# A change to a kernel

A Trainium2 kernel in raw Bass. Each change is traced through the code before it is run; then its result is given, and at the end why.

## The inputs

From the reference program:

~~~python
D_MODEL = 1024
BATCH = 1
SEQ = 512
DEPTH = 2
DIL_GROUPS = ((128, 1), (512, 4), (2048, 16))
N_GROUPS = 3
A_HEADS = 8
A_HEAD_DIM = 64
A_WIDTH = N_GROUPS * A_HEADS * A_HEAD_DIM
A_OUT = A_HEADS * A_HEAD_DIM
ROT_DIM = A_HEAD_DIM // 4
ROPE_THETA = 500000.0
ATT_BLOCK = 128
NEG_INF = -1e30
R_HEADS = 4
R_KEY_DIM = 128
R_VAL_DIM = 256
R_QK = R_HEADS * R_KEY_DIM
R_V = R_HEADS * R_VAL_DIM
R_CHUNK = 128
R_ROT_BASE = 10000.0
D_FF = 4 * D_MODEL
NORM_EPS = 1e-6
_SIZES = (A_WIDTH, A_WIDTH, A_WIDTH, R_QK, R_QK, R_V, R_V, D_MODEL, D_MODEL)
D_IN = sum(_SIZES)
SPLIT_POINTS = tuple(sum(_SIZES[:i + 1]) for i in range(len(_SIZES) - 1))
kernel_name = "dilated_attn_retention_gated_hybrid"
_drawn_inputs = setup_inputs
def setup_inputs(seed: int = 0) -> dict:
    key = jax.random.key(seed)
    ks = jax.random.split(key, 10)
    f32 = jnp.float32
    def w(k, shape, fan_in):
        return jax.random.normal(k, shape, f32) * (fan_in ** -0.5)
    def gain(k, shape):
        return 1.0 + 0.05 * jax.random.normal(k, shape, f32)
    return {
        "x": jax.random.normal(ks[0], (BATCH, SEQ, D_MODEL), f32),
        "mix_norm": gain(ks[1], (DEPTH, D_MODEL)),
        "w_in": w(ks[2], (DEPTH, D_MODEL, D_IN), D_MODEL),
        "w_a": w(ks[3], (DEPTH, A_OUT, D_MODEL), A_OUT),
        "w_b": w(ks[4], (DEPTH, R_V, D_MODEL), R_V),
        "w_o": w(ks[5], (DEPTH, D_MODEL, D_MODEL), D_MODEL),
        "ffn_norm": gain(ks[6], (DEPTH, D_MODEL)),
        "w_up": w(ks[7], (DEPTH, D_MODEL, D_FF), D_MODEL),
        "w_down": w(ks[8], (DEPTH, D_FF, D_MODEL), D_FF),
        "final_norm": gain(ks[9], (D_MODEL,)),
    }
def setup_inputs(seed=0):
    import zlib
    import numpy as np
    out = dict(_drawn_inputs(seed))
    spreads = {}
    factors = {}
    for name, (base, spread) in spreads.items():
        noise = np.random.default_rng([zlib.crc32(name.encode()), seed]).standard_normal(out[name].shape)
        drawn = base * np.exp(spread * noise) if base else spread * noise
        out[name] = __import__('jax').numpy.asarray(drawn.astype(out[name].dtype))
    for name, factor in factors.items():
        out[name] = (out[name] * factor).astype(out[name].dtype)
    return out
~~~

## The kernel

This version passes the check below. Parts that the changes do not touch are left out, as marked.

~~~python
from contextlib import ExitStack
import concourse.bass as bass
from concourse import mybir
P = 128
F32 = mybir.dt.float32
F32R = mybir.dt.float32r
BF16 = mybir.dt.bfloat16
ALU = mybir.AluOpType
ACT = mybir.ActivationFunctionType
EPS = 1e-6
HALVES = (slice(0, 1024), slice(1024, 2048))
SHUFFLE = [(i + 8 if i < 8 else i - 8) if i < 16 else i for i in range(32)]
UNIT_CREDIT = 4
MM_CREDIT = 4
BANK_CREDIT = 1
WARM = 14
def trunk(nc, a):
    S = a["x"].shape[1]
    D = a["x"].shape[2]
    DEPTH = a["w_in"].shape[0]
    KT = D // P
    TB = S // P
    FF = a["w_up"].shape[2]
    GROUPS, PAIRS = 3, 4
    DH = 64
    A_W = GROUPS * PAIRS * P
    HEADS = 2 * PAIRS
    RH, RV = 4, 256
    AW = PAIRS * P
    KA = AW // P
    CH = FF // D
# ... lines 32 to 36 left out
    V_U, P_U, G_U, O_U, M_U = 2, 6, 4, 2, 8
# ... lines 38 to 41 left out
    M0 = O0 + 2 * O_U
    LU = M0 + CH * M_U
    LQ = LU - P0
    with ExitStack() as ctx:
# ... lines 46 to 49 left out
        def sem(name):
            return ctx.enter_context(nc.semaphore(name))
        ident = sb("ident", [P, P], F32)
        ones = sb("ones", [P, P], F32)
        inv_d = sb("inv_d", [P, 1], F32)
        gains = sb("gains", [P, 2 * DEPTH + 1, KT], F32)
        gain = sb("gain", [P, 2, KT], F32)
        std = sb("std", [P, TB], F32)
        rstd = sb("rstd", [P, 2 * TB], F32)
        eps = sb("eps", [P, 1], F32)
# ... lines 60 to 129 left out
        u_hi, u_lo = z_hi, z_lo
# ... lines 131 to 134 left out
        ssum = at("N", "ssum", [P, S], F32)
        sq = at("N", "sq", [P, 2, S], F32)
        diag = at("N", "diag", [P, TB, P], F32)
        hn = at("N", "hn", [P, 2, S], F32)
        relu = at("N", "relu", [P, 2, S], F32)
        relu2 = at("N", "relu2", [P, 2, S], F32)
        x_nat = at("X", "x_nat", [P, TB, D], F32)
        stage = at("Y", "stage", [P, TB, D], F32)
        for k_, v_ in top.items():
            assert v_ <= nc.sbuf_usable_end, (k_, v_, nc.sbuf_usable_end)
        pj = [ps(f"pj{i}", S) for i in range(2)]
        sc = ps("sc", 2 * S)
        pt = ps("pt", 2 * S)
        yo = ps("yo", S)
        rb = ps("rb", S)
        sigR = [qkR[:, 0, :], prob[:, 0, :]]
        sqR = [qkR[:, 1, :], prob[:, 1, :]]
# ... lines 152 to 158 stand in the diff
        ident_in = sem("ident_in")
        tables_in = sem("tables_in")
        tables_done = sem("tables_done")
        const_set = sem("const_set")
        X_PIECES = ((0, 1), (1, 2), (2, 4), (4, 6), (6, 8))
        x_in = [sem(f"x_in{i}") for i in range(len(X_PIECES))]
        first_in = [sem(f"first_in{i}") for i in range(2)]
        first_hi = sem("first_hi")
        first_lo = sem("first_lo")
        x_spilled = sem("x_spilled")
        x_back = sem("x_back")
# ... lines 170 to 177 left out
        bank_free = [sem(f"bank_free{i}") for i in range(2)]
        sq_done = sem("sq_done")
        sum_done = sem("sum_done")
        mean_done = sem("mean_done")
        std_done = sem("std_done")
        rstd_done = sem("rstd_done")
# ... lines 184 to 190 left out
        hn_done = sem("hn_done")
# ... lines 192 to 238 left out
        ret_scaled = sem("ret_scaled")
        z_done = sem("z_done")
        g_sigmoid = sem("g_sigmoid")
        silu_done = sem("silu_done")
        gate_sigmoid = sem("gate_sigmoid")
        relu_scaled = sem("relu_scaled")
        split_hi = sem("split_hi")
        split_done = sem("split_done")
        merged = sem("merged")
        m_hi_done = sem("m_hi_done")
        m_ready = sem("m_ready")
# ... lines 250 to 255 stand in the diff
        st0 = [sum(S - P * i for i in range(j)) for j in range(TB)]
        ST_ORDER = (0, 1, 2, 3)
        ST_BANK = (0, 0, 0, S - P)
        def score_bank(j):
            return (sc, pt)[j % 2]
        def keys(side, j):
            return slice(2 * P, 4 * P) if side else slice(0 if j >= 1 else P, 2 * P)
        def by_residue(v):
            return v.rearrange("p (m r) -> p r m", r=4)
        block = ctx.enter_context(nc.Block())
        w_in_t = a["w_in"].rearrange("l (k p) (t c) -> l p k t c", p=P, c=P)
# ... lines 267 to 279 left out
        def _(sp):
            def x_piece(i):
                c = slice(X_PIECES[i][0] * P, X_PIECES[i][1] * P)
                sp.dma_start(x_nat[:, :, c], a["x"].rearrange("b (t p) d -> p (b t) d", p=P)[:, :, c]).then_inc(x_in[i], 16)
            x_piece(0)
            def load(n, halves, opens=None):
                for i, (dst, src) in enumerate(halves):
# ... lines 287 to 289 left out
                    sp.dma_start(dst, src).then_inc(landed[i], 16)
# ... lines 291 to 302 left out
            for l in range(0, DEPTH):
                def value_weights(g):
                    for u in range(V_U):
                        d = raw[:].rearrange("p (k c) -> p k c", k=4)
                        n = l * LU + V0 + g * V_U + u
# ... lines 308 to 322 left out
                def residues_of_rstd():
                    sp.wait_ge(rstd_done, l + 1)
                    sp.dma_start(rstd_scratch.rearrange("(b p) c -> p b c", p=P), rstd[:, 0:TB].unsqueeze(2),
                                 allow_slow_non_contiguous=True).then_inc(rstd_sent, 16)
                    sp.wait_ge(rstd_sent, l * 16 + 16)
                    sp.dma_start(rstd[:, TB:2 * TB], rstd_scratch.rearrange("(p r) c -> p (r c)", r=TB)).then_inc(rstd_res, 16)
# ... lines 329 to 347 left out
                def last_two(i):
                    n = l * LU + P0 + i * P_U
# ... lines 350 to 360 left out
                def spread_rows(J):
# ... lines 362 to 365 left out
                    for hh in range(2):
                        src = by_head[hh].unsqueeze(0).to_broadcast([DH, 2, S])
                        sp.dma_start(spread_share[hh * DH:(hh + 1) * DH], src).then_inc(share_in, 16)
# ... lines 369 to 406 left out
            for b in range(TB):
                for i in range(2):
                    c = slice(i * S, (i + 1) * S)
                    sp.wait_ge(f_staged[i], b + 1)
                    sp.dma_start(out_v[b][:, c], stage[:, b, c]).then_inc(out_done, 16)
            sp.wait_ge(out_done, 16 * 2 * TB)
        @block.scalar
        def _(act):
            nc.scalar.dma_start(ident[:], a["ident"]).then_inc(ident_in, 16)
# ... lines 416 to 430 left out
            def square(J, k):
                if k >= 2:
                    act.wait_ge(sum_done, J * (KT - 1) + max(k - 2, 1))
                nc.scalar.activation(sq[:, k % 2, :], x[:, k, :], ACT.Square).then_inc(sq_done, 1)
            def split(J, k):
                act.wait_ge(hn_done, J * KT + k + 1)
                nc.scalar.copy(h_hi[:, k, :], hn[:, k % 2, :]).then_inc(h_hi_done, 1)
# ... lines 438 to 442 left out
            def rms(i):
                act.wait_ge(mean_done, i + 1)
                nc.scalar.activation(std[:], rb[:, 0:TB], ACT.Sqrt, bias=eps[:]).then_inc(std_done, 1)
# ... lines 446 to 476 left out
            for l in range(0, DEPTH):
# ... lines 478 to 491 left out
                def rot_in(i, u, o):
                    t = 2 * u + o
                    act.wait_ge(mm_done, (l * LU + P0 + i * P_U + u) * 2 + o + 1 + MM_CREDIT)
                    act.wait_ge(rot_out, (l * PAIRS + i) * 8 + t + 1)
                    if u < GROUPS:
                        nc.scalar.copy(rot[:], pj[o][:]).then_inc(bank_free[o], 1)
                    else:
                        nc.scalar.copy(rot[:], pj[o][:])
                        nc.scalar.copy(swp[0:64, :], pj[o][64:128, :])
                        nc.scalar.copy(swp[64:128, :], pj[o][0:64, :]).then_inc(bank_free[o], 1)
                def exp(J, j):
                    for hh in range(2):
                        for side in range(2):
                            act.wait_ge(att_masked, (J * 4 + j) * 4 + 2 * hh + side + 1)
                            c, at_ = keys(side, j), side * TB + j
                            nc.scalar.activation(probs[j % 2][:, hh, c], probs[j % 2][:, hh, c], ACT.Exp, scale=-1.0,
                                                 bias=stats[:, at_, 0, hh:hh + 1],
                                                 accum_out=stats[:, at_, 1, hh:hh + 1]).then_inc(att_exp, 1)
# ... lines 510 to 521 left out
                def rows_copy(J):
                    act.wait_ge(rows_turned, J + 1)
                    nc.scalar.copy(rows, yo[0:2 * 2 * TB, 0:P]).then_inc(rows_out, 1)
                def vR_out(i, o):
                    act.wait_ge(mm_done, (l * LU + P0 + i * P_U + 4) * 2 + o + 1 + MM_CREDIT)
                    if o == 0:
                        act.wait_ge(ret_mm, (l * PAIRS + i) * 2 + 1 + 1)
                    for half in range(2):
                        b = 2 * o + half
                        dst = vR_hi[:, b, :] if b < TB - 1 else vR_last[:]
                        mm = nc.scalar.activation(dst, pj[o][:, half * RV:(half + 1) * RV], ACT.Copy,
                                                  scale=rstd[:, b:b + 1])
                    mm.then_inc(vr_hi, 1)
# ... lines 535 to 542 left out
                def ret_square(J, e):
                    act.wait_ge(ret_out, J * 2 + e + 1)
                    nc.scalar.activation(sqR[e], rb[:], ACT.Square).then_inc(ret_sq, 1)
                def gate_sig(i, o):
                    act.wait_ge(bank_free[o], banks(l, P0, P_U, i, 6) + BANK_CREDIT)
# ... lines 548 to 551 left out
                def ret_root(J):
                    act.wait_ge(ret_mean, J + 1)
                    nc.scalar.activation(root, rb[:], ACT.Sqrt, bias=eps[:], scale=1.0 / RV).then_inc(ret_std, 1)
# ... lines 555 to 602 left out
                last = l * PAIRS + PAIRS - 1
                ret_square(last, 0)
                gate_sig(PAIRS - 1, 1)
                share_power(last)
                ret_square(last, 1)
                ret_hi(last)
                def split_z(ks):
                    for k in ks:
                        nc.scalar.copy(z_hi[:, k, :], z[:, k, :]).then_inc(split_hi, 1)
                def gate(p, u, o):
                    act.wait_ge(bank_free[o], l * LQ + G0 - P0 + p * G_U + u + 1 + BANK_CREDIT)
# ... lines 614 to 621 left out
                ret_root(last)
                rows_copy(last)
# ... lines 624 to 640 left out
                def added(u, o, count):
                    act.wait_ge(bank_free[o], count + BANK_CREDIT)
                for u in range(4):
                    ahead(l, O0, O_U, 0, u)
                    for o in range(2):
                        added(u, o, l * LQ + O0 - P0 + u + 1)
                        square(2 * l + 1, 2 * u + o)
                        split(2 * l + 1, 2 * u + o)
                def relu_out(c, u, o):
                    act.wait_ge(mm_done, (l * LU + M0 + c * M_U + u) * 2 + o + 1 + MM_CREDIT)
                    nc.scalar.activation(relu[:, o, :], pj[o][:], ACT.Relu).then_inc(bank_free[o], 1)
                def u_split(c, u, o):
                    t = 2 * u + o if u < 8 else 8 + o
                    act.wait_ge(relu2_done, (l * CH + c) * 8 + t + 1)
                    nc.scalar.copy(u_hi[:, t % 8, :], relu2[:, o, :]).then_inc(u_hi_done, 1)
                def up(c, u):
                    ahead(l, M0, M_U, c, u)
                    for o in range(2):
                        relu_out(c, u, o)
                        u_split(c, u, o)
                ahead(l, M0, M_U, 0, 0)
                relu_out(0, 0, 0)
                relu_out(0, 0, 1)
                u_split(0, 0, 0)
                u_split(0, 0, 1)
                for c in range(0, CH - 1):
                    for u in (1, 2, 3):
                        up(c, u)
                    for u in (4, 5, 6, 7):
                        ahead(l, M0, M_U, c, u)
# ... lines 671 to 689 stand in the diff
            nc.gpsimd.memset(inv_d[:], 1.0 / D).then_inc(const_set, 1)
            nc.gpsimd.memset(eps[:], EPS).then_inc(const_set, 1)
            nc.gpsimd.memset(shares[:], 0.0).then_inc(const_set, 1)
            for l in range(0, DEPTH):
                for i in range(0, PAIRS):
                    J = l * PAIRS + i
                    q = l * LQ + i * P_U
                    for u in range(4):
                        for o in range(2):
                            pool.wait_ge(bank_free[o], q + u + 1 + BANK_CREDIT)
                            pool.wait_ge(rot_out, J * 8 + 2 * u + o + 1)
                            pool.wait_ge(tables_done, l + 1)
                            nc.gpsimd.tensor_tensor(rcos[:], rot[:], cosA if u < 3 else cosR,
                                                    ALU.mult).then_inc(rot_cos, 1)
        @block.vector
        def _(dve):
            for s in bank_free:
                dve.sem_inc(s, BANK_CREDIT)
# ... lines 708 to 719 left out
            def lo(n, s):
                for i in range(2):
                    lo_half(n, s, i)
            def scale(J, k, g):
                if k >= 2:
                    dve.wait_ge(h_ready, J * KT + k - 1)
                nc.vector.tensor_scalar(hn[:, k % 2, :], x[:, k, :], g[:, k:k + 1], None,
                                        ALU.mult).then_inc(hn_done, 1)
            def add_square(J, k):
                dve.wait_ge(sq_done, J * KT + k + 1)
                if k > 1:
                    dve.wait_ge(sum_done, J * (KT - 1) + k - 1)
                nc.vector.tensor_tensor(ssum[:], sq[:, 0, :] if k == 1 else ssum[:], sq[:, k % 2, :],
                                        ALU.add).then_inc(sum_done, 1)
            def split(J, k):
                dve.wait_ge(h_hi_done, J * KT + k + 1)
                nc.vector.tensor_tensor(h_lo[:, k, :], hn[:, k % 2, :], h_hi[:, k, :],
                                        ALU.subtract).then_inc(h_ready, 1)
            def scale_and_split(J, k, g):
                scale(J, k, g)
# ... lines 740 to 742 left out
            def scale_in_place(J, k, g):
                dve.wait_ge(sq_done, J * KT + k + 1)
                nc.vector.tensor_scalar(x[:, k, :], x[:, k, :], g[:, k:k + 1], None, ALU.mult).then_inc(hn_done, 1)
            def rms(i):
                dve.wait_ge(std_done, i + 1)
                nc.vector.reciprocal(rstd[:, 0:TB], std[:]).then_inc(rstd_done, 1)
                dve.wait_ge(rstd_done, i + 1)
            def rms_diag(l):
                for b in range(TB):
                    mm = nc.vector.tensor_scalar(diag[:, b, :], ident[:], rstd[:, b:b + 1], None, ALU.mult)
                mm.then_inc(diag_done, 1)
            def rms_spread(l):
                dve.wait_ge(spread_done, l + 1)
                nc.vector.tensor_copy(rstd_all[:], rb[:]).then_inc(rstd_all_done, 1)
                dve.wait_ge(rstd_all_done, 2 * l + 1)
            def rms_squared(l):
                dve.wait_ge(total_done, l + 1)
                nc.vector.tensor_scalar(rstd_all[:], rb[:], 1.0 / D, EPS, ALU.mult, ALU.add).then_inc(mean_sq, 1)
                dve.wait_ge(mean_sq, l + 1)
                nc.vector.reciprocal(rstd_all[:], rstd_all[:]).then_inc(rstd_all_done, 1)
                dve.wait_ge(rstd_all_done, 2 * l + 2)
            def x_scale(k):
                dve.wait_ge(x_init, k + 1)
                scale(0, k, gains[:, 0, :])
# ... lines 767 to 793 left out
            for l in range(0, DEPTH):
                nc.vector.tensor_scalar(gain[:].rearrange("p w k -> p (w k)"),
                                        gains[:, l * 2 + 1:l * 2 + 3, :].rearrange("p w k -> p (w k)"), 1.0, None,
                                        ALU.mult).then_inc(gain_set, 1)
# ... lines 798 to 802 left out
                for g in range(GROUPS):
                    if g > 0:
                        lo(l * LU + V0 + g * V_U + 2, 0)
                    for b in range(TB):
                        if b < TB - 1:
                            dve.wait_ge(v_done, (l * GROUPS + g) * (TB - 1) + b + 1)
                        else:
                            dve.wait_ge(mm_done, (l * LU + V0 + g * V_U + 2) * 2 + MM_CREDIT)
                        at_ = b if g == 0 else TB + b
                        if g == 1 and b == 0:
                            dve.wait_ge(rstd_res, l * 16 + 16)
                        nc.vector.tensor_scalar(vA[:, b, g * AW:(g + 1) * AW], vbanks[g][b],
                                                rstd[:, at_:at_ + 1], None, ALU.mult).then_inc(v_out, 1)
# ... lines 816 to 819 left out
                for i in range(4):
                    mm = nc.vector.tensor_tensor(tables[:, i, :], tables[:, i, :], rstd_all[:], ALU.mult)
                mm.then_inc(tables_done, 1)
                def rotary(i, u, o):
                    t = 2 * u + o
                    J = l * PAIRS + i
                    dve.wait_ge(bank_free[o], l * LQ + i * P_U + u + 1 + BANK_CREDIT)
# ... lines 827 to 832 left out
                    nc.vector.tensor_tensor(swp[:], swp[:], sinA if u < GROUPS else sinR,
                                            ALU.mult).then_inc(rot_sin, 1)
                    dve.wait_ge(rot_sin, J * 8 + t + 1)
                    dve.wait_ge(rot_cos, J * 8 + t + 1)
                    if u == 0:
                        nc.vector.tensor_tensor(qk[:, t, :], rcos[:], swp[:], ALU.add).then_inc(rot_out, 1)
                    elif u < GROUPS:
                        nc.vector.tensor_tensor(qk[:, t, :].rearrange("p (r m) -> p r m", r=4),
                                                by_residue(rcos[:]), by_residue(swp[:]),
                                                ALU.add).then_inc(rot_out, 1)
                    else:
                        nc.vector.tensor_tensor(qkR[:, o, :], rcos[:], swp[:], ALU.add).then_inc(rot_out, 1)
                def masked(J, j):
# ... lines 846 to 851 left out
                    for hh in range(2):
                        for side in range(2):
                            c, at_ = keys(side, j), side * TB + j
                            nc.vector.tensor_tensor_reduce(
# ... lines 856 to 858 left out
                                accum_out=stats[:, at_, 0, hh:hh + 1]).then_inc(att_masked, 1)
                def u_copy(J, jj):
# ... lines 861 to 866 left out
                    nc.vector.tensor_scalar(to, own, 1.0, None, ALU.mult).then_inc(u_out, 1)
                    to = by_residue(U[:, 1, :])[:, 2 * jj:2 * jj + 2]
                    nc.vector.tensor_scalar(to, by_res, 1.0, None, ALU.mult).then_inc(u_out, 1)
# ... lines 870 to 876 left out
                def shares_end(J):
                    own, res = stats[:, 0:TB], other[:]
                    dve.wait_ge(share_exp, J + 1)
                    nc.vector.tensor_tensor(own[:, :, 1, :], share[:, :, 0, :], own[:, :, 1, :], ALU.mult).then_inc(share_step, 1)
                    nc.vector.tensor_tensor(res[:, :, 1, :], share[:, :, 1, :], res[:, :, 1, :], ALU.mult).then_inc(share_step, 1)
                    dve.wait_ge(share_step, J * 4 + 2)
                    nc.vector.tensor_tensor(least[:], own[:, :, 1, :], res[:, :, 1, :], ALU.add).then_inc(share_step, 1)
                    dve.wait_ge(share_step, J * 4 + 3)
                    nc.vector.reciprocal(least[:], least[:]).then_inc(share_step, 1)
                    dve.wait_ge(share_step, J * 4 + 4)
                    nc.vector.tensor_tensor(share, share, least[:].unsqueeze(2).to_broadcast([P, TB, 2, 2]),
                                            ALU.mult).then_inc(share_done, 1)
                def y_of(i):
                    return y[:, i, :]
                def y_sum(i):
# ... lines 892 to 894 left out
                    for side in range(2):
                        nc.vector.tensor_tensor(U[:, side, :], U[:, side, :], spread_share[:, side, :],
                                                ALU.mult).then_inc(u_scaled, 1)
                    dve.wait_ge(u_scaled, J * 2 + 2)
                    nc.vector.tensor_tensor(y_of(i), U[:, 0, :], U[:, 1, :], ALU.add).then_inc(y_done, 1)
                def st_decayed(J, j):
# ... lines 901 to 905 left out
                    nc.vector.tensor_tensor(dst, rb[:, ST_BANK[j]:ST_BANK[j] + w], decay[:, 0:w], ALU.mult).then_inc(st_out, 1)
# ... lines 907 to 916 left out
                def vR_low(i, o):
                    J = l * PAIRS + i
                    dve.wait_ge(vr_hi, J * 2 + o + 1)
                    for half in range(2):
                        b = 2 * o + half
                        if b < TB - 1:
                            mm = nc.vector.scalar_tensor_tensor(
                                out=vR_lo[:, b, :], in0=pj[o][:, half * RV:(half + 1) * RV], scalar=rstd[:, b:b + 1],
                                in1=vR_hi[:, b, :], op0=ALU.mult, op1=ALU.subtract)
                    mm.then_inc(bank_free[o], 1)
                def z_of(i, e):
                    return z[:, 2 * i + e, :]
                def ret_copy(i, e):
                    dve.wait_ge(ret_mm, (l * PAIRS + i) * 2 + e + 1 + 2)
                    nc.vector.tensor_scalar(z_of(i, e), rb[:], 1.0, None, ALU.mult).then_inc(ret_out, 1)
                def gate_scale(i, o):
                    dve.wait_ge(mm_done, (l * LU + P0 + i * P_U + 5) * 2 + o + 1 + MM_CREDIT)
                    nc.vector.tensor_tensor(silu[:, o, :], pj[o][:], rstd_all[:], ALU.mult).then_inc(bank_free[o], 1)
                def silu_gate(J, o):
                    dve.wait_ge(g_sigmoid, J * 2 + o + 1)
                    nc.vector.tensor_tensor(silu[:, o, :], silu[:, o, :], sigR[o], ALU.mult).then_inc(silu_done, 1)
                def ret_add(J):
                    dve.wait_ge(ret_sq, J * 2 + 2)
                    nc.vector.tensor_tensor(sqR[0], sqR[1], sqR[0], ALU.add).then_inc(ret_sum, 1)
# ... lines 941 to 943 left out
                def ret_inverse(J):
                    dve.wait_ge(ret_std, J + 1 + 1)
                    nc.vector.reciprocal(root, root).then_inc(ret_rstd, 1)
                def ret_scale(i, e):
# ... lines 948 to 951 left out
                    nc.vector.tensor_tensor(silu[:, e, :], silu[:, e, :], root, ALU.mult).then_inc(ret_scaled, 1)
                    dve.wait_ge(ret_scaled, J * 2 + e + 1)
                    nc.vector.tensor_tensor(z_of(i, e), z_of(i, e), silu[:, e, :], ALU.mult).then_inc(z_done, 1)
# ... lines 955 to 994 left out
                for i in range(0, PAIRS - 1):
# ... lines 996 to 1006 left out
                    lo(n + 9, 1)
# ... lines 1008 to 1011 left out
                def split_z(ks):
                    for k in ks:
# ... lines 1014 to 1020 left out
                def gate(p, u, o):
                    dve.wait_ge(mm_done, (l * LU + G0 + p * G_U + u) * 2 + o + 1 + MM_CREDIT)
                    dve.wait_ge(m_ready, (l * 4 + p) * 2 + o + 1)
                    nc.vector.tensor_tensor((sA, sB)[u][:, o, :], pj[o][:], rstd_all[:],
                                            ALU.mult).then_inc(bank_free[o], 1)
                def merge(p):
                    J = l * 4 + p
                    n = l * LU + G0 + p * G_U
                    q = l * LQ + G0 - P0 + p * G_U
                    for u, dst in ((2, sB), (3, sA)):
                        for o in range(2):
# ... lines 1032 to 1035 left out
                            nc.vector.tensor_tensor(dst[:, o, :], pj[o][:], dst[:, o, :],
                                                    ALU.mult).then_inc(bank_free[o], 1)
                        if u == 2:
                            lo(n + 4, 0)
                    for o in range(2):
                        dve.wait_ge(bank_free[o], q + 4 + BANK_CREDIT)
                        nc.vector.tensor_tensor(sA[:, o, :], sA[:, o, :], sB[:, o, :], ALU.add).then_inc(merged, 1)
                    for o in range(2):
                        at_ = 2 * p + o
                        mh, ml = m_hi[:, at_, :], m_lo[:, at_, :]
                        dve.wait_ge(merged, J * 2 + o + 1)
                        nc.vector.tensor_scalar(mh, sA[:, o, :], 1.0, None, ALU.mult).then_inc(m_hi_done, 1)
                        dve.wait_ge(m_hi_done, J * 2 + o + 1)
                        nc.vector.tensor_tensor(ml, sA[:, o, :], mh, ALU.subtract).then_inc(m_ready, 1)
                g0 = l * LU + G0
                last = l * PAIRS + PAIRS - 1
# ... lines 1052 to 1054 left out
                ret_inverse(last)
                lo(g0 + 2, 0)
# ... lines 1057 to 1062 left out
                lo(g0 + 3, 1)
# ... lines 1064 to 1066 left out
                nc.vector.tensor_tensor(sB[:, 0, :], pj[0][:], sB[:, 0, :], ALU.mult).then_inc(bank_free[0], 1)
                for j in range(1, PAIRS):
                    y_split(j)
                for p in range(0, 3):
                    merge(p)
                    for u in range(2):
                        lo(g0 + p * G_U + 5 + u, (1 + u) % 2)
                        for o in range(2):
                            gate(p + 1, u, o)
                    lo(g0 + p * G_U + 7, 1)
                merge(3)
                def x_add(n, t, o):
                    dve.wait_ge(mm_done, n * 2 + o + 1 + MM_CREDIT)
                    nc.vector.tensor_tensor(x[:, t, :], pj[o][:], x[:, t, :], ALU.add).then_inc(bank_free[o], 1)
                dve.wait_ge(gain_set, l + 1)
                dve.wait_ge(x_back, l * 16 + 16)
                for u in range(4):
                    lo(l * LU + O0 + u + 1, (u + 1) % 2)
                    for o in range(2):
                        x_add(l * LU + O0 + u, 2 * u + o, o)
                        dve.wait_ge(bank_free[o], l * LQ + O0 - P0 + u + 1 + BANK_CREDIT)
                        scale_and_split(2 * l + 1, 2 * u + o, gain[:, 0, :])
                def relu_square(c, u, o):
                    t = 2 * u + o if u < 8 else 8 + o
                    dve.wait_ge(bank_free[o], l * LQ + M0 - P0 + c * M_U + u + 1 + BANK_CREDIT)
                    nc.vector.tensor_tensor(relu2[:, o, :], relu[:, o, :], rstd_all[:], ALU.mult).then_inc(relu_scaled, 1)
                    dve.wait_ge(relu_scaled, (l * CH + c) * 8 + t + 1)
                    nc.vector.tensor_tensor(relu2[:, o, :], relu2[:, o, :], relu[:, o, :],
                                            ALU.mult).then_inc(relu2_done, 1)
                    dve.wait_ge(u_hi_done, (l * CH + c) * 8 + t + 1)
                    nc.vector.tensor_tensor(u_lo[:, t % 8, :], relu2[:, o, :], u_hi[:, t % 8, :],
                                            ALU.subtract).then_inc(u_ready, 1)
                lo(l * LU + M0 + 1, 1)
                rms_squared(l)
                for o in range(2):
                    relu_square(0, 0, o)
                for c in range(0, CH - 1):
                    for u in (1, 2, 3, 4, 5, 6, 7, 8):
                        lo(l * LU + M0 + c * M_U + u + 1, (u + 1) % 2)
                        for o in range(2):
                            if 4 <= u < 8:
                                x_add(l * LU + M0 + c * M_U + u, 2 * (u - 4) + o, o)
                            else:
                                relu_square(c, u, o)
                for u in (1, 2, 3):
# ... lines 1112 to 1120 stand in the diff
                        dve.wait_ge(bank_free[o], l * LQ + M0 - P0 + (CH - 1) * M_U + u + 1 + BANK_CREDIT)
                        if l < DEPTH - 1:
                            scale_and_split(2 * l + 2, t, gain[:, 1, :])
                        else:
# ... lines 1125 to 1135 stand in the diff
            pe.sem_inc(ret_mm, 2)
            pe.wait_ge(const_set, 1)
            def warm_up(n):
                for _ in range(n):
                    nc.tensor.matmul(rb[:, 0:P], ones[:], ones[:], start=True, stop=True)
            warm_up(WARM // 2)
            pe.wait_ge(ident_in, 16)
            pe.wait_ge(const_set, 4)
            def x_turn(k):
                for i, (k0, k1) in enumerate(X_PIECES):
                    if k == k0:
                        pe.wait_ge(x_in[i], 16)
                if k >= 4:
                    pe.wait_ge(x_init, k - 3)
                for b in range(TB):
                    last = nc.tensor.transpose(tbank[k % 4][:, b * P:(b + 1) * P], x_nat[:, b, k * P:(k + 1) * P],
                                               ident[:])
                last.then_inc(x_turned, 1)
# ... lines 1154 to 1156 left out
            def mean(J):
                pe.wait_ge(sum_done, (J + 1) * (KT - 1))
                for b in range(TB):
                    mm = nc.tensor.matmul(rb[:, b:b + 1], ssum[:, b * P:(b + 1) * P], inv_d[:], start=True, stop=True)
                mm.then_inc(mean_done, 1)
            def total(l):
                pe.wait_ge(sum_done, (2 * l + 2) * (KT - 1))
                nc.tensor.matmul(rb[:], ones[:], ssum[:], start=True, stop=True).then_inc(total_done, 1)
            def spread(l):
                pe.wait_ge(diag_done, l + 1)
                for b in range(TB):
                    mm = nc.tensor.matmul(rb[:, b * P:(b + 1) * P], ones[:], diag[:, b, :], start=True, stop=True)
                mm.then_inc(spread_done, 1)
            def weights(n, half=1):
                pe.wait_ge(lo_done, n * 2 + half + 1 + UNIT_CREDIT)
            def three(out, s, wc, acts, first, last):
                nc.tensor.matmul(out, w_hi[s][:, wc], acts[0], start=first, stop=False)
                nc.tensor.matmul(out, w_hi[s][:, wc], acts[1], start=False, stop=False)
                return nc.tensor.matmul(out, w_lo[s][:, wc], acts[0], start=False, stop=last)
            def tile_half(s, o, acts, ks, kt=KT, ready=None, by_tile=False):
                for k in ks:
                    if ready:
                        ready(k)
                    at_ = o * 1024 + k * P if by_tile else k * 256 + o * P
                    mm = three(pj[o][:], s, slice(at_, at_ + P),
                               (acts[0][:, k, :], acts[1][:, k, :]), k == 0, k == kt - 1)
                if ks[-1] == kt - 1:
                    mm.then_inc(mm_done, 1)
            def unit(n, q, s, acts, kt=KT, ready=None, behind=(None, None)):
                def first(k):
                    if k % (KT // 2) == 0:
                        weights(n, k // (KT // 2))
                    if ready:
                        ready(k)
                for o in range(2):
                    pe.wait_ge(bank_free[o], q + BANK_CREDIT)
                    if o == 1 and kt < KT:
                        weights(n)
                    tile_half(s, o, acts, range(kt), kt, first if o == 0 else None)
# ... lines 1196 to 1198 left out
            for l in range(DEPTH):
                def values_half(g, u):
                    for kk in range(4):
                        k = 4 * u + kk
                        n = l * LU + V0 + g * V_U + u
                        if n == 0 and kk == 0:
                            pe.wait_ge(first_lo, 1)
                        elif n == 0 and kk == 1:
                            weights(n, 0)
                        elif kk % 2 == 0:
                            weights(n, kk // 2)
# ... lines 1210 to 1213 left out
                        w = slice(kk * 512, kk * 512 + 512)
                        for b in range(TB):
                            if k == 0 and g == 2:
                                pe.wait_ge(v_out, (l * GROUPS + 1) * TB + b + 1)
                            if k == 0 and g == 1:
                                if b == TB - 1:
                                    pe.wait_ge(std_done, l + 1)
                                elif l == 0:
                                    pe.wait_ge(x_init, KT)
                                elif b >= 1:
                                    pe.wait_ge(bank_free[b - 1], l * LQ + BANK_CREDIT)
# ... lines 1225 to 1231 left out
                            mm = nc.tensor.matmul(out, hl, w_hi[u][:, w], start=False, stop=(k == KT - 1))
                            if k == KT - 1 and b < TB - 1:
                                mm.then_inc(v_done, 1)
# ... lines 1235 to 1237 left out
                    mm.then_inc(mm_done, 2)
                values_half(0, 0)
                values_half(0, 1)
                mean(2 * l)
# ... lines 1242 to 1246 left out
                def queries_keys(i, behind=(None, None)):
                    for u in range(GROUPS):
                        for o in range(2):
                            pe.wait_ge(bank_free[o], l * LQ + i * P_U + u + BANK_CREDIT)
# ... lines 1251 to 1254 left out
                def scores(J, j):
# ... lines 1256 to 1264 left out
                    for g, to, k in ((0, c, own), (1, slice(2 * P, 3 * P), Q), (2, slice(3 * P, 4 * P), Q)):
                        for hh in range(2):
                            part = slice(hh * DH, hh * DH + DH)
                            mm = nc.tensor.matmul(to_bank[:, hh * S + to.start:hh * S + to.stop], qk[part, 2 * g, Q],
                                                  qk[part, 2 * g + 1, k], start=True, stop=True)
                    mm.then_inc(att_qk, 1)
                def turn(J, j):
                    pe.wait_ge(att_exp, (J * 4 + j + 1) * 4)
                    for hh in range(2):
                        for b in range(keys(0, j).start // P, 4):
                            mm = nc.tensor.transpose(score_bank(j)[:, hh * S + b * P:hh * S + (b + 1) * P],
                                                     probs[j % 2][:, hh, b * P:(b + 1) * P], ident[:])
                    mm.then_inc(att_turned, 1)
                def values(i, jj):
# ... lines 1279 to 1284 left out
                    for j in (2 * jj, 2 * jj + 1):
                        for side in range(2):
                            at_ = (j % 2) * 2 * P + side * P
                            terms = [(0, 0, j - 1), (1, 0, j)][0 if j else 1:] if side == 0 else [(2, 1, j), (3, 2, j)]
                            for t, (blk, g, vb) in enumerate(terms):
                                for hh in range(2):
                                    part = slice(hh * DH, hh * DH + DH)
                                    w = g * AW + i * P + hh * DH
                                    mm = nc.tensor.matmul(bank[part, at_:at_ + P], vA[:, vb, w:w + DH],
                                                          probTs[j][:, hh, blk * P:(blk + 1) * P],
                                                          start=(t == 0), stop=(t == len(terms) - 1))
                    mm.then_inc(att_pv, 1)
                def st(i, j):
# ... lines 1298 to 1305 left out
                    at_ = ST_BANK[j]
                    out, k, q = rb[:, at_:at_ + S - q0], slice(j * P, (j + 1) * P), slice(q0, S)
# ... lines 1308 to 1310 left out
                def ret(i, e):
                    J = l * PAIRS + i
                    if e == 0:
                        pe.wait_ge(st_lo, (J + 1) * (TB - 1))
                        for o in range(2):
                            pe.wait_ge(bank_free[o], l * LQ + i * P_U + 5 + BANK_CREDIT)
# ... lines 1317 to 1319 left out
                    for j in range(TB):
                        out, v, t = rb[:, j * P:S], slice(e * P, (e + 1) * P), slice(st0[j], st0[j] + S - j * P)
# ... lines 1322 to 1325 left out
                        else:
                            mm = nc.tensor.matmul(out, vR_last[:, v], ST_last[:], start=False, stop=True)
                    mm.then_inc(ret_mm, 1)
                def ret_ones(J):
                    pe.wait_ge(ret_sum_lo, J + 1)
                    pe.wait_ge(ret_out, J * 2 + 2)
                    nc.tensor.matmul(rb[:], ones[:].bitcast(F32R), square_hi[:], start=True, stop=False)
                    nc.tensor.matmul(rb[:], ones[:].bitcast(F32R), square_lo[:], start=False, stop=True).then_inc(ret_mean, 1)
                def share_rows(J):
                    pe.wait_ge(share_done, J + 1)
                    nc.tensor.matmul(yo[:, 0:P], shares[:], ident[:], start=True, stop=True).then_inc(rows_turned, 1)
                def attend(i):
                    J = l * PAIRS + i
                    n = l * LU + P0 + i * P_U
                    q = l * LQ + i * P_U
                    for s in range(12):
                        u, o, half = 3 + s // 4, s // 2 % 2, s % 2
                        sl = u % 2
                        if s % 4 == 0:
                            weights(n + u, 1 if u == 4 else 0)
                        if s % 4 == (2 if u == 3 else 1) and u != 4:
                            weights(n + u, 1)
                        if half == 0:
                            pe.wait_ge(bank_free[o], q + u + BANK_CREDIT)
                        if u != 4:
                            tile_half(sl, o, h, range(4 * half, 4 * half + 4), by_tile=(u == 3))
                        else:
                            b = 2 * o + half
                            out = pj[o][:, half * RV:(half + 1) * RV]
                            for k in range(KT):
                                w = slice(k * 256, k * 256 + 256)
# ... lines 1357 to 1359 left out
                                mm = nc.tensor.matmul(out, hl, w_hi[sl][:, w], start=False, stop=(k == KT - 1))
                            if half == 1:
                                mm.then_inc(mm_done, 1)
# ... lines 1363 to 1393 left out
                def gates(p, first=(None, None)):
                    n = l * LU + G0 + p * G_U
                    q = l * LQ + G0 - P0 + p * G_U
                    unit(n, q, 0, h, behind=first)
# ... lines 1398 to 1400 left out
                last = l * PAIRS + PAIRS - 1
                gates(0, (lambda: pair_end(PAIRS - 1), lambda: pair_mean(last)))
                for p in range(1, 4):
                    gates(p)
                for u in range(4):
                    unit(l * LU + O0 + u, l * LQ + O0 - P0 + u, u % 2, (m_hi, m_lo), KT,
                         (lambda k: pe.wait_ge(m_ready, l * KT + k + 1 + 2)) if u == 0 else None)
                def mlp(c, us, ready=None, behind=(None, None)):
                    n = l * LU + M0 + c * M_U
                    q = l * LQ + M0 - P0 + c * M_U
                    for u in us:
                        acts = h if u < 4 or u == 8 else (u_hi, u_lo)
                        wait_u = lambda k: pe.wait_ge(u_ready, (l * CH + c) * 8 + k + 1)
                        unit(n + u, q + u, u % 2, acts, KT, wait_u if u == 4 else ready, behind)
                mlp(0, (0,), lambda k: pe.wait_ge(h_ready, l * 2 * KT + KT + k + 1),
# ... lines 1416 to 1440 stand in the diff
    pos = np.arange(S, dtype=f)
    def tables(half, base):
        inv = (f(1.0) / (f(base) ** (np.arange(half, dtype=f) / f(half)))).astype(f)
        ang = (pos[None, :] * inv[:, None]).astype(f)
        return np.cos(ang).astype(f), np.sin(ang).astype(f)
    cosA, sinA = np.ones((P, S), f), np.zeros((P, S), f)
    c, s = tables(8, 500000.0)
    for h in (0, 64):
        cosA[h:h + 8], cosA[h + 8:h + 16] = c, c
        sinA[h:h + 8], sinA[h + 8:h + 16] = -s, s
    c, s = tables(64, 10000.0)
    cosR, sinR = np.concatenate([c, c]), np.concatenate([-s, s])
# ... lines 1453 to 1462 left out
    return {"tables": tables, "decay": np.ascontiguousarray(decay.transpose(1, 0, 2)),
            "mask": mask, "ident": np.eye(P, dtype=f)}
# ... lines 1465 to 1484 left out
~~~

## The check

Each version is built for the chip and then run in the instruction-level simulator with its race detector on. The run must end, and the outputs must be finite and agree with the reference within bounds. A version can fail by a data race, a semaphore race, a deadlock, NaN or inf, wrong values, a read of memory that it has not written, or a refusal by the build. The simulator fills memory that was never written with NaN and refuses most reads of bytes that still belong to an earlier tile.

## Change 1, to the kernel above

~~~diff
--- before.py
+++ after.py
@@ -152,7 +152,8 @@
         root = prob[:, 1, :]
         xbank = [sc[:, 0:S], sc[:, S:2 * S], pt[:, 0:S], pt[:, S:2 * S]]
         tbank = [yo[:], rb[:], pj[0][:], pj[1][:]]
-        fbank = [xbank[0:2], xbank[2:4], [yo[:], pj[0][:]], [pj[1][:], rb[:]]]
+        fbank = [xbank[0:2], xbank[2:4], [yo[:], xbank[0]], [xbank[1], xbank[2]]]
+        token_half = (slice(0, 2 * P), slice(2 * P, 4 * P))
         vbanks = [xbank, [yo[:], pj[0][:], pj[1][:], rb[:]], xbank]
         gains_in = sem("gains_in")
         mask_in = sem("mask_in")
@@ -250,6 +251,14 @@
         relu2_done = sem("relu2_done")
         u_hi_done = sem("u_hi_done")
         u_ready = sem("u_ready")
+        half_mm = sem("half_mm")
+        half_added = sem("half_added")
+        half_sq = sem("half_sq")
+        half_sum = sem("half_sum")
+        half_gain = sem("half_gain")
+        half_mean = sem("half_mean")
+        half_std = sem("half_std")
+        half_rstd = sem("half_rstd")
         f_turned = sem("f_turned")
         f_staged = [sem(f"f_staged{i}") for i in range(2)]
         out_done = sem("out_done")
@@ -671,19 +680,31 @@
                     up(c, 8)
                 for u in (1, 2, 3):
                     up(CH - 1, u)
-                for u in (4, 5, 6, 7):
+                for u in (4, 5, 6, 7) if l < DEPTH - 1 else (4, 5, 6):
                     ahead(l, M0, M_U, CH - 1, u)
                     for o in range(2):
                         added(u, o, l * LQ + M0 - P0 + (CH - 1) * M_U + u + 1)
                         square(2 * l + 2, 2 * (u - 4) + o)
                         if l < DEPTH - 1:
                             split(2 * l + 2, 2 * (u - 4) + o)
-            rms(DEPTH)
-            act.wait_ge(rstd_done, DEPTH + 1)
-            for b in range(TB):
-                act.wait_ge(f_turned, b + 1)
-                nc.scalar.activation(stage[:, b, 0:S], fbank[b][0], ACT.Copy,
-                                     scale=rstd[:, b:b + 1]).then_inc(f_staged[0], 1)
+            def half_square(hf, k):
+                act.wait_ge(half_added, 2 * hf + k - 6 + 1)
+                act.wait_ge(sum_done, 2 * DEPTH * (KT - 1) + k - 2)
+                c = token_half[hf]
+                nc.scalar.activation(sq[:, k % 2, c], x[:, k, c], ACT.Square).then_inc(half_sq, 1)
+            def half_root(hf):
+                act.wait_ge(half_mean, hf + 1)
+                c = slice(2 * hf, 2 * hf + 2)
+                nc.scalar.activation(std[:, c], rb[:, c], ACT.Sqrt, bias=eps[:]).then_inc(half_std, 1)
+            for hf in range(2):
+                half_square(hf, 6)
+                half_square(hf, 7)
+                half_root(hf)
+                act.wait_ge(half_rstd, hf + 1)
+                for b in (2 * hf, 2 * hf + 1):
+                    act.wait_ge(f_turned, 2 * b + 1)
+                    nc.scalar.activation(stage[:, b, 0:S], fbank[b][0], ACT.Copy,
+                                         scale=rstd[:, b:b + 1]).then_inc(f_staged[0], 1)
         @block.gpsimd
         def _(pool):
             nc.gpsimd.memset(ones[:], 1.0).then_inc(const_set, 1)
@@ -1112,9 +1133,8 @@
                     lo(l * LU + M0 + (CH - 1) * M_U + u + 1, (u + 1) % 2)
                     for o in range(2):
                         relu_square(CH - 1, u, o)
-                for u in (4, 5, 6, 7):
-                    if u < 7 or l < DEPTH - 1:
-                        lo(l * LU + M0 + (CH - 1) * M_U + u + 1, (u + 1) % 2)
+                for u in (4, 5, 6, 7) if l < DEPTH - 1 else (4, 5, 6):
+                    lo(l * LU + M0 + (CH - 1) * M_U + u + 1, (u + 1) % 2)
                     for o in range(2):
                         t = 2 * (u - 4) + o
                         x_add(l * LU + M0 + (CH - 1) * M_U + u, t, o)
@@ -1125,11 +1145,51 @@
                             if t >= 1:
                                 add_square(2 * l + 2, t)
                             scale_in_place(2 * l + 2, t, gain[:, 1, :])
-            rms(DEPTH)
-            for b in range(TB):
-                dve.wait_ge(f_turned, b + 1)
+            def half_add(hf, o):
+                dve.wait_ge(half_mm, 2 * hf + o + 1)
+                c = token_half[hf]
+                nc.vector.tensor_tensor(x[:, 6 + o, c], pj[o][:, c], x[:, 6 + o, c], ALU.add).then_inc(half_added, 1)
+            def half_sums(hf, o):
+                dve.wait_ge(half_sq, 2 * hf + o + 1)
+                if o == 0:
+                    dve.wait_ge(sum_done, (2 * DEPTH + 1) * (KT - 1) - 2)
+                else:
+                    dve.wait_ge(half_sum, 1)
+                c = token_half[hf]
+                nc.vector.tensor_tensor(ssum[:, c], ssum[:, c], sq[:, o, c], ALU.add).then_inc(half_sum, 1)
+            def half_scale(hf, o):
+                dve.wait_ge(half_sq, 2 * hf + o + 1)
+                c = token_half[hf]
+                nc.vector.tensor_scalar(x[:, 6 + o, c], x[:, 6 + o, c], gain[:, 1, 6 + o:7 + o], None,
+                                        ALU.mult).then_inc(half_gain, 1)
+            def half_inverse(hf):
+                dve.wait_ge(half_std, hf + 1)
+                c = slice(2 * hf, 2 * hf + 2)
+                nc.vector.reciprocal(rstd[:, c], std[:, c]).then_inc(half_rstd, 1)
+                dve.wait_ge(half_rstd, hf + 1)
+            def staged(b):
+                dve.wait_ge(f_turned, 2 * b + 2)
                 nc.vector.tensor_scalar(stage[:, b, S:D], fbank[b][1], rstd[:, b:b + 1], None,
                                         ALU.mult).then_inc(f_staged[1], 1)
+            half_add(0, 0)
+            half_sums(0, 0)
+            half_scale(0, 0)
+            half_add(0, 1)
+            half_sums(0, 1)
+            half_scale(0, 1)
+            half_inverse(0)
+            half_add(1, 0)
+            staged(0)
+            half_sums(1, 0)
+            half_scale(1, 0)
+            staged(1)
+            half_add(1, 1)
+            dve.wait_ge(half_added, 4)
+            nc.vector.tensor_scalar(hn[:, 1, token_half[1]], x[:, 7, token_half[1]], gain[:, 1, 7:8], None,
+                                    ALU.mult).then_inc(half_gain, 1)
+            half_inverse(1)
+            staged(2)
+            staged(3)
         @block.tensor
         def _(pe):
             pe.sem_inc(mm_done, MM_CREDIT)
@@ -1416,25 +1476,60 @@
                     (lambda: total(l), None))
                 for c in range(CH - 1):
                     mlp(c, range(1, 9))
-                mlp(CH - 1, range(1, 8))
+                mlp(CH - 1, range(1, 8) if l < DEPTH - 1 else range(1, 7))
+            n_last, q_last = DEPTH * LU - 1, DEPTH * LQ - 1
+            def half_tile(hf, o, ks):
+                if ks[0] == 0:
+                    if hf == 0:
+                        pe.wait_ge(bank_free[o], q_last + BANK_CREDIT)
+                    else:
+                        pe.wait_ge(half_added, o + 1)
+                c = token_half[hf]
+                for k in ks:
+                    if hf == 0 and o == 0 and k % (KT // 2) == 0:
+                        weights(n_last, k // (KT // 2))
+                    at_ = k * 256 + o * P
+                    mm = three(pj[o][:, c], 1, slice(at_, at_ + P), (u_hi[:, k, c], u_lo[:, k, c]), k == 0, k == KT - 1)
+                if ks[-1] == KT - 1:
+                    mm.then_inc(half_mm, 1)
             def out_turn(b, ks):
                 for k in ks:
-                    pe.wait_ge(hn_done, 2 * DEPTH * KT + k + 1)
-                    mm = nc.tensor.transpose(fbank[b][k // TB][:, k % TB * P:(k % TB + 1) * P],
-                                             x[:, k, b * P:(b + 1) * P], ident[:])
-                if ks[-1] == KT - 1:
-                    mm.then_inc(f_turned, 1)
+                    src = x[:, k, b * P:(b + 1) * P]
+                    if k >= 6:
+                        pe.wait_ge(half_gain, 2 * (b // 2) + k - 6 + 1)
+                        if k == 7 and b >= 2:
+                            src = hn[:, 1, b * P:(b + 1) * P]
+                    else:
+                        pe.wait_ge(hn_done, 2 * DEPTH * KT + k + 1)
+                    mm = nc.tensor.transpose(fbank[b][k // TB][:, k % TB * P:(k % TB + 1) * P], src, ident[:])
+                    if k % TB == TB - 1:
+                        mm.then_inc(f_turned, 1)
+            def half_mean_part(hf, src, first, last):
+                for b in (2 * hf, 2 * hf + 1):
+                    mm = nc.tensor.matmul(rb[:, b:b + 1], src[:, b * P:(b + 1) * P], inv_d[:], start=first, stop=last)
+                if last:
+                    mm.then_inc(half_mean, 1)
+            half_tile(0, 0, range(KT))
+            half_tile(0, 1, range(KT))
             out_turn(0, range(0, 6))
             out_turn(1, range(0, 6))
-            for o in range(2):
-                pe.wait_ge(bank_free[o], DEPTH * LQ + BANK_CREDIT)
-            out_turn(2, range(0, 6))
-            out_turn(3, range(0, 4))
-            mean(2 * DEPTH)
-            for b in range(3):
-                out_turn(b, range(6, KT))
-            pe.wait_ge(std_done, DEPTH + 1)
-            out_turn(3, range(4, KT))
+            half_tile(1, 0, range(0, 4))
+            pe.wait_ge(half_sum, 2)
+            half_mean_part(0, ssum, True, True)
+            half_tile(1, 0, range(4, KT))
+            out_turn(0, range(6, KT))
+            out_turn(1, range(6, KT))
+            half_tile(1, 1, range(KT))
+            pe.wait_ge(half_sum, 3)
+            pe.wait_ge(half_std, 1)
+            half_mean_part(1, ssum, True, False)
+            out_turn(2, range(0, 4))
+            pe.wait_ge(half_sq, 4)
+            half_mean_part(1, sq[:, 1, :], False, True)
+            pe.wait_ge(f_staged[0], 2)
+            out_turn(2, range(4, KT))
+            pe.wait_ge(f_staged[1], 1)
+            out_turn(3, range(0, KT))
 def constants(S, D):
     import numpy as np
     f = np.float32
~~~

### Trace

1. Hunks in order.
 - Banks: `fbank` entries 2 and 3 become `[yo, xbank[0]]` and `[xbank[1], xbank[2]]`, reusing the `sc`/`pt` halves; `token_half` splits the 512 tokens.
 - Eight new `half_*` semaphores.
 - ACT: last-layer loop stops at u=6; `half_square`, `half_root`, staging of `fbank[b][0]` on `f_turned`.
 - DVE: last-layer loop stops at u=6; `half_add`, `half_sums`, `half_scale`, `half_inverse`, `staged`, and one write of `hn[:, 1, half 1]`.
 - PE: last unit becomes `half_tile` into `pj[o]` halves; `out_turn` increments `f_turned` every four k; means go to `rb` by `half_mean_part`.

2. Bank reuse. `out_turn(2, 4..7)` writes `xbank[0]` = `fbank[0][0]`, last read by ACT for b=0. The line before is `pe.wait_ge(f_staged[0], 2)`, which covers b=0 and b=1. `out_turn(3)` writes `xbank[1]` = `fbank[0][1]`, read by `staged(0)`, and `xbank[2]` = `fbank[1][0]`, read by ACT for b=1. `pe.wait_ge(f_staged[1], 1)` and the earlier wait cover them. `rb` is no longer a turn bank. Closed.

3. Last unit. `n_last = DEPTH*LU-1` is M0+(CH-1)*M_U+7 of the last layer, since LU = M0+CH*M_U. DVE's u=6 trip issues `lo(... + 7, 1)`, slot 1, and `half_tile` reads slot 1 after `weights(n_last, 0)` and `weights(n_last, 1)`. `q_last` equals the old q+7. The interior of `ahead` is left out, so the removed u=7 call cannot be checked; the printed lines show no consumer of a unit beyond n_last. For hf=1, `pe.wait_ge(half_added, o + 1)` holds the `pj[o]` writes until DVE has read half 0. For o=0 it needs 1, for o=1 it needs 2. The `start=True` of half 1 clears written bits over the bank, not data, and half 0 is already consumed. Closed.

4. Sums and squares. DVE's `add_square` for t=1..5 brings `sum_done` to 2*DEPTH*7+5, which is `(2*DEPTH+1)*7-2`, the value `half_sums(.,0)` awaits. `half_square(hf,6)` waits for +4, so `sq[:,0]` was read at t=4; k=7 waits for +5, so `sq[:,1]` was read at t=5. `half_added` runs 1,2,3,4 for (0,0),(0,1),(1,0),(1,1) and `half_square` awaits exactly those. `half_sum` reaches 3, matching PE's waits 2 and 3. `half_gain` reaches 1,2,3 and then 4 at the `hn` write; `out_turn` awaits 1,2 for b<2 and 3,4 for b≥2. Those counts close.

5. Write of `hn[:, 1, half 1]`. Earlier readers of `hn` are ACT's copy and DVE's subtract. DVE waits on `h_hi_done` before each subtract, and the last norm uses `scale_in_place`. `half_added` ≥ 4 orders the read of `x[:, 7]`. PE reads the half after `half_gain` ≥ 4. ACT's square reads the same `x` bytes, and both only read. Closed.

6. `f_turned` by hand. `if k % TB == TB - 1` increments at k=3 and k=7. PE's order:
 - `out_turn(0, 0..5)`: k=3 gives 1.
 - `out_turn(1, 0..5)`: k=3 gives 2.
 - `half_tile(1, 0, 4..7)`: `half_mm` = 3.
 - `out_turn(0, 6..7)`: k=7 gives 3.
 - `out_turn(1, 6..7)`: gives 4.
 - Then 5 and 6 for b=2, 7 and 8 for b=3.

 ACT awaits `2 * b + 1` = 1, 3, 5, 7, for which the first half-banks of b=0, 1, 2, 3 (values 1, 2, 5, 7) are done. DVE's `staged(b)` awaits `2 * b + 2` = 2, 4, 6, 8. For b=1, 2, 3 the values needed are 4, 6, 8. For b=0 the value needed is 3, and the wait is for 2.

7. Does anything else order `staged(0)` behind the transposes of b=0, k=6 and 7? DVE's program before it is `half_inverse(0)` then `half_add(1, 0)`. `half_inverse(0)` waits on `half_std` 1, which follows `half_mean` 1, issued by PE before `half_tile(1, 0, 4..7)`. `half_add(1, 0)` waits on `half_mm` 3, incremented by the last matmul of `half_tile(1, 0)`. PE issues `out_turn(0, range(6, KT))` just after that matmul. Its `half_gain` waits for 1 and 2 were satisfied by earlier DVE work, so neither side holds the other back.

 Hence the DVE read of `fbank[0][1]` = `xbank[1]`, all 512 columns, is unordered with PE's writes to columns 256..511 of the same bank. DVE is busy only with a 256-column add between `half_mm` 3 and that read, so the two can also meet in time. The Trainium skill's PSUM page says that a TensorE write and a VectorE read in one bank and quadrant at once is a collision, even at disjoint columns. This is a data race on every schedule in the sense of ordering.

8. `half_mean_part(1, ssum, True, False)`. It issues b=2 with start on `rb[:, 2:3]`, then b=3 with start on `rb[:, 3:4]`. Both groups stay open. Does b=3's start harm b=2? By the skill's PSUM page, `first_mm` clears the bits of the whole 2 KiB bank over the quadrants written, so column 2's bit is cleared. The later `half_mean_part(1, sq[:, 1, :], False, True)` finds column 2's bit clear and overwrites, leaving only the k=7 part of the mean, about an eighth. Column 3 accumulates correctly. On a chip, tokens 256..383 would be scaled by roughly √8 too much: wrong values, finite. In hf=0 the groups are single matmuls, so nothing is lost there.

9. Deadlock check. PE waits for `half_sum` 2 after `half_tile(1, 0, 0..3)`; DVE reaches it from `half_mm` 2 and `half_sq` 2, both earlier. `half_std` 1 follows `half_mean` 1. PE's `half_sq` 4 needs `half_added` 4, thus DVE past `staged(1)`, which needs `f_turned` 4, already issued. ACT reaches `half_square(1, 6)` after staging b=1 at `f_turned` 3. `f_staged[0]` ≥ 2 comes before that. No cycle.

10. `stage` is written while `half_tile(1, 1)` still reads `u_hi`, `u_lo` and weights. The placement of region "Y" against those is left out, so this is not decided.

11. Ranking. The unordered read by `staged(0)` is met first, before `half_mean_part(1)` runs, and the race detector sees it without needing a bad value. The two open groups in `rb` would be a failure later. The forecast is a data race on the `xbank[1]` bank.

Verdict before the run: it fails with a data race (chance of passing: 3 in 100).

### Result

The version failed with a data race.

~~~text
PsumBankConflict: PSUM bank conflict (core 0): DVE READ(sc) and the earlier PE WRITE(sc) both use PSUM bank 3, partitions 0-31, and nothing orders them: the earlier instruction is PE instruction #9122 and engine DVE is only synchronized with PE instructions through #9120.
Prior Instruction I-16985 :  PE Matmult wait:S[half_gain]>=2 out=[dt.float32@sc_set+896:[[1024, 128], [1, 128]]] in=[dt.float32@ident_set:[[128, 128], [1, 128]], dt.float32@x_set+3584:[[4096, 128], [1, 128]]] start_tensor_calc=True stop_tensor_calc=True is_transpose=True tile_size=(128, 128) tile_position=(0, 0)  update:S[f_turned]++1
Current Instruction I-6727 : DVE TensorScalarPtr wait:S[f_turned]>=2 out=[dt.float32@stage_87_set+512:[[4096, 128], [1, 512]]] in=[dt.float32@sc_set+512:[[1024, 128], [1, 512]], dt.float32@rstd_set:[[8, 128], [1, 1]]] op0=AluOpType.mult reverse0=False op1=AluOpType.bypass reverse1=False apply_transpose=False is_tensor_scalar_addr=False is_scalar_tensor_tensor=False is_tensor_tensor_scan=False negate_second_output=False  update:S[f_staged1]++1
~~~

## Trying a fix

Step 7: DVE's `f_turned` >= 2 covers only PE #9120, while `staged(0)` needs count 3, completed after #9122 in sc bank 3. Step 8 found the next fault: rb's two open mean groups. Wait for 3; close each group before the next start.

~~~diff
--- before.py
+++ after.py
@@ -1169,5 +1169,5 @@
                 dve.wait_ge(half_rstd, hf + 1)
             def staged(b):
-                dve.wait_ge(f_turned, 2 * b + 2)
+                dve.wait_ge(f_turned, max(3, 2 * b + 2))
                 nc.vector.tensor_scalar(stage[:, b, S:D], fbank[b][1], rstd[:, b:b + 1], None,
                                         ALU.mult).then_inc(f_staged[1], 1)
@@ -1505,9 +1505,10 @@
                     if k % TB == TB - 1:
                         mm.then_inc(f_turned, 1)
-            def half_mean_part(hf, src, first, last):
+            def half_mean_part(hf, srcs):
                 for b in (2 * hf, 2 * hf + 1):
-                    mm = nc.tensor.matmul(rb[:, b:b + 1], src[:, b * P:(b + 1) * P], inv_d[:], start=first, stop=last)
-                if last:
-                    mm.then_inc(half_mean, 1)
+                    for i, src in enumerate(srcs):
+                        mm = nc.tensor.matmul(rb[:, b:b + 1], src[:, b * P:(b + 1) * P], inv_d[:],
+                                              start=(i == 0), stop=(i == len(srcs) - 1))
+                mm.then_inc(half_mean, 1)
             half_tile(0, 0, range(KT))
             half_tile(0, 1, range(KT))
@@ -1516,5 +1517,5 @@
             half_tile(1, 0, range(0, 4))
             pe.wait_ge(half_sum, 2)
-            half_mean_part(0, ssum, True, True)
+            half_mean_part(0, (ssum,))
             half_tile(1, 0, range(4, KT))
             out_turn(0, range(6, KT))
@@ -1523,8 +1524,7 @@
             pe.wait_ge(half_sum, 3)
             pe.wait_ge(half_std, 1)
-            half_mean_part(1, ssum, True, False)
             out_turn(2, range(0, 4))
             pe.wait_ge(half_sq, 4)
-            half_mean_part(1, sq[:, 1, :], False, True)
+            half_mean_part(1, (ssum, sq[:, 1, :]))
             pe.wait_ge(f_staged[0], 2)
             out_turn(2, range(4, KT))
~~~

Count 3 follows both late transposes of b=0, and their `half_gain` waits are met earlier, so no cycle forms. Each mean of b=2 and b=3 now sums `ssum` and the last square inside one group, after `half_sum` 3 and `half_sq` 4. The later counts and bank reuses close by the printed lines. The main risk is the left-out placement of `stage` in region "Y" against operands of the last unit, now read while staging begins. Chance of passing: 82 in 100.

The patched version passed the check.

The pass bears out the two-part patch together; no run tested the mean hunks alone, and the patched version was not run on a chip. It cures both faults. It gives up issuing the `ssum` matmuls ahead of `out_turn(2, range(0, 4))`; a separate bank for b=3 should keep that. "covers only PE #9120" is false: that is likely where `half_mm` 3 leads. Count 3 is raised by #9122 itself, not "after" it.

## Why change 1 failed

One counter raised by interleaved tiles says only how many increments PE has made, not which tile they came from. Before the change `f_turned` rose once per block, after its last transpose, and the blocks ended in order, so `b + 1` was right.

The deciding rule is that two engines on one PSUM bank and the same 32-partition quadrant need an order between them. A chip could be harmed too: the PSUM page has a TensorE write beside a VectorE read in one bank and quadrant as `PSUM_COLLISION` with wrong data, and the read can also come too early. Not run.

The trace in hindsight. The forecast was right. Steps 6 and 7 decided it, and they hold.

Step 8's second fault, the b=3 start clearing the bits of b=2 in `rb`, follows from the printed code and the PSUM page, but no run showed it. The patched version does not have it: each block's mean is one closed group, so a later start clears bits that no further matmul of an earlier group needs. The pass does not settle that fault in the failing version. Step 3 on `ahead` and step 10 on `stage` rested on left-out lines; the patched version passed with both as they were.

To carry over. When one semaphore counts events from several interleaved tiles, number its increments in the producer's issue order and compare each wait with that list, rather than with a formula in the tile index.
